# A change to a kernel

A Trainium2 kernel in raw Bass. Each change is traced through the code before it is run; then its result is given, and at the end why.

## The inputs

From the reference program:

~~~python
D_MODEL = 1024
BATCH = 1
SEQ = 256
DEPTH = 2
M_HEADS = 4
M_HEAD_DIM = 256
M_WIDTH = M_HEADS * M_HEAD_DIM
M_CHUNK = 128
CONV_WIDTH = 5
ATT_SLOTS = 8
ATT_HEAD_DIM = 64
ATT_PATTERNS = ((128, 1), (512, 4), (2048, 16))
N_PATTERNS = 3
ATT_HEADS = ATT_SLOTS * N_PATTERNS
ATT_WIDTH = ATT_HEADS * ATT_HEAD_DIM
ATT_OUT = ATT_SLOTS * ATT_HEAD_DIM
D_FF = -(-8 * D_MODEL // (3 * 256)) * 256
DN_ALPHA = (2 * DEPTH) ** 0.25
DN_BETA = (8 * DEPTH) ** -0.25
LN_EPS = 1e-5
NEG = -1e30
IN_SECTIONS = (2 * M_WIDTH, M_WIDTH, M_WIDTH, 4 * M_HEADS, 3 * ATT_WIDTH, 2 * D_MODEL)
N_IN = sum(IN_SECTIONS)
SSM_HEAD_DIM = 64
SSM_HEADS = D_MODEL // SSM_HEAD_DIM
SSM_WIDTH = SSM_HEADS * SSM_HEAD_DIM
SSM_GROUPS = 2
SSM_STATE = 128
SSM_CONV = 7
SSM_CHUNK = 128
ATTN_HEAD_DIM = 64
ATTN_HEADS = D_MODEL // ATTN_HEAD_DIM
ATTN_KV_HEADS = ATTN_HEADS // 4
ATTN_WIDTH = ATTN_HEADS * ATTN_HEAD_DIM
KV_WIDTH = ATTN_KV_HEADS * ATTN_HEAD_DIM
WINDOW = 128
ATTN_BLOCK = 128
def setup_inputs(seed=0):
    out = dict(first_inputs(seed))
    for name, value in second_inputs(seed + 1).items():
        if name != "x":
            out[name + "_2"] = value
    return out
def setup_inputs(seed=0):
    import zlib
    import numpy as np
    out = dict(_drawn_inputs(seed))
    spreads = {}
    factors = {'conv_w': 3.649,
     'conv_b': 64.0,
     'gn_w': 32.603,
     'b_ada': 3.549,
     'conv_b_2': 3.745,
     'attn_sink_2': 8.0,
     'ffn_conv_b_2': 8.0}
    for name, (base, spread) in spreads.items():
        noise = np.random.default_rng([zlib.crc32(name.encode()), seed]).standard_normal(out[name].shape)
        drawn = base * np.exp(spread * noise) if base else spread * noise
        out[name] = __import__('jax').numpy.asarray(drawn.astype(out[name].dtype))
    for name, factor in factors.items():
        out[name] = (out[name] * factor).astype(out[name].dtype)
    return out
~~~

## The kernel

This version passes the check below. Parts that the changes do not touch are left out, as marked.

~~~python
from contextlib import ExitStack
import math
import numpy as np
import concourse.bass as bass
from concourse import mybir
F32 = mybir.dt.float32
F32R = mybir.dt.float32r
ACT = mybir.ActivationFunctionType
ALU = mybir.AluOpType
AX = mybir.AxisListType.X
P = 128
T = 256
TT = T // P
D = 1024
KT = D // P
# ... lines 16 to 37 left out
BANKS = 4
# ... lines 39 to 41 left out
V_CB = V_CW + TAPS1 * 2 * KT
V_GN = V_CB + 2 * KT
V_LN1G, V_LN1B, V_LN2G, V_LN2B = (V_GN + KT * n for n in range(1, 5))
V_QS = V_LN2B + KT
# ... lines 46 to 50 left out
def due(chunks, step):
    def until(n):
        return n + (AHEAD - 1 if chunks[n][0] in PROMPT else AHEAD) if n >= 0 else AHEAD - 1
    n = chunks.index(step)
# ... lines 55 to 67 left out
def plan_first():
# ... lines 69 to 76 left out
    plan = [("u", 0)]
    for i in range(8):
        plan += [("qk", i)] + [("gate", 0)] * (i == 0) + [("gate_rows", 0)] * (i == 5) + [plain[i], ("qk_silu", i)]
        plan += [("h", i)] * (i < 4) + [("gate_send", 0)] * (i == 3)
# ... lines 81 to 84 left out
    plan += interleave(heads, ada[:KT])
# ... lines 86 to 95 left out
    plan += interleave(att, ada[KT:3 * KT // 2])
    plan += [("wa", 0), ("wa", 1), ("wb", 0), ("wb", 1), ("wa", 2), ("wa", 3)]
    plan += [("wo", i) for i in range(4)] + [("ln", 0), ("u", 1)]
    for i in range(FP + 1):
        if i < FP:
            plan += [("w1", i), ("w3", i)] + [("h", 4)] * (i == 0)
        if i >= 1:
            plan += [("w2", i - 1)]
        if i < 4:
            plan += [ada[3 * KT // 2 + i]]
        if 2 <= i < 2 + KT:
            plan += [("ada_next", i - 2)]
    return plan + [("ln", 1)]
PROMPT = ("o", "gbr", "xbc", "ak2", "av2", "aq2", "z", "wo2")
# ... lines 110 to 124 left out
def first_block(nc, ctx, A, hT, k):
    def sb(name, shape, dtype=F32):
        return ctx.enter_context(nc.sbuf_tensor(name, shape, dtype))
    def sem(name):
        return ctx.enter_context(nc.semaphore(name))
    ones_d, ident, eps, one = k["ones_d"], k["ident"], k["eps"], k["one"]
    vsum = k["vsum"]
    PB, MB = k["PB"], k["MB"]
# ... lines 133 to 151 left out
    scale = column("head_scale", [P, TT, 2], 128)
# ... lines 153 to 164 left out
    ctx.enter_context(nc.sbuf_tensor("area1", [P, (106 * KB + 512 + area - nc.sbuf_base) // 4], F32))
    def place(name, shape, at, dtype=F32):
        shift = 0 if at < 60 else 128 if name.startswith("uP") else 512 if at >= 76 else 0
        return nc.alloc_sbuf_tensor_at(name, shape, dtype, offset=area + at * KB + shift)
# ... lines 169 to 194 left out
    S = place("S", [P, 2, 2, 2 * T], 76)
# ... lines 196 to 204 left out
    sth = [cth, cacc]
    s_landed = [sem(f"weights_landed{i}") for i in range(RING)]
    s_used = sem("weights_used")
# ... lines 208 to 281 left out
    NB = [MB, PB]
    def local(step):
        kind, N = step
# ... lines 285 to 291 left out
        return (kind, N) in HELD1 or kind == "wa" and N % 4 == 3
# ... lines 293 to 295 left out
    def done(step):
        return 2 * MAIN1.index(step) + 2
    def turn(step):
        return ROTATED1.index(step) % BANKS
    def taken(step):
        kind, N, l, i = local(step)
# ... lines 302 to 306 left out
    def rests(step, half):
        return 2 * MAIN1.index(step) + half + 1
    def raw_half(step, half):
        return raw[:, CHUNKS1.index(step) % RING, half * HALF:(half + 1) * HALF]
    def part(w, step, half):
        return w[:, MAIN1.index(step) % SPLIT, half * HALF:(half + 1) * HALF]
    def subtract(eng, step, half):
        eng.wait_ge(s_hi, 2 * MAIN1.index(step) + half + 1)
# ... lines 315 to 322 left out
    def await_raw(sp, c):
        last = CHUNKS1[c]
        if last[0] in MODULATION:
            sp.wait_ge(s_ada, ADAS.index(last) + 1)
# ... lines 327 to 346 left out
    k.update(place=place, cen=cen, sq=sq, rstd=rstd, lnv=lnv, fold=fold, vecs=vecs, zc=zc, await_raw=await_raw,
             load_raw=load_raw, load_gates=load_gates, round_first=round_first, rest_first=rest_first,
             modulations=(s_ada, len(ADAS)), products=(s_used, 2 * len(MAIN1)), last_var=(s_var, 2 * DEPTH),
             wgates=(wgate, wgate_hi, wgate_lo), s_scaled=s_scaled, rstd1=rstd, turned=(s_hm, MH * DEPTH))
# ... lines 351 to 365 left out
    def tensor(pe):
# ... lines 367 to 369 left out
        def bank(step):
            n = ROTATED1.index(step)
            if n >= BANKS:
                pe.wait_ge(*taken(ROTATED1[n - BANKS]))
            return PB[n % BANKS]
# ... lines 375 to 389 left out
        def project_first(step, x, ready, idle=0):
# ... lines 391 to 393 left out
            slot = MAIN1.index(step) % SPLIT
# ... lines 395 to 403 left out
        def project_tokens(step, x):
            out = bank(step)
            split(step, 1)
            slot = MAIN1.index(step) % SPLIT
# ... lines 408 to 608 left out
    def scalar(act):
# ... lines 610 to 617 left out
        def round_weights(n, halves=(0, 1)):
# ... lines 619 to 621 left out
            c = CHUNKS1.index(step)
            act.wait_ge(s_landed[c % RING], 16 * (c // RING + 1))
            for half in halves:
# ... lines 625 to 627 left out
        for step in PLAN1:
# ... lines 629 to 649 left out
            elif kind == "gate_rows":
# ... lines 651 to 654 left out
                link(act.activation(lsg[:], lsg[:], ACT.Exp, scale=-1.0))
                act.activation(lsg[:], lsg[:], ACT.Ln, bias=one[0:MH, :]).then_inc(s_lsg, 1)
            elif kind == "qk":
# ... lines 658 to 660 left out
                for half in range(2):
                    tile = 2 * i + half
                    act.activation(sth[i % 2][:, half, :], PB[b][:, half * T:(half + 1) * T], ACT.Identity,
                                   scale=conv_w(l, pad, tile), bias=vecs[:, l, V_CB + tile:V_CB + tile + 1])
                act.activation(zc[:, i % 2, :, pad:pad + T], PB[b][:].rearrange("p (a t) -> p a t", a=2),
                               ACT.Copy).then_inc(s_zc, 1)
            elif kind == "qk_silu":
                act.wait_ge(s_cacc, N + 1)
                act.activation(qkT[:, 2 * i:2 * i + 2, :], sth[i % 2][:], ACT.Silu).then_inc(s_qk, 1)
# ... lines 670 to 673 left out
            elif kind == "v":
                b = result(step)
                for tt in range(TT):
                    ins = act.activation(vM[:, tt, i * T:(i + 1) * T], PB[b][:, tt * T:(tt + 1) * T], ACT.Copy,
                                         accum_out=vsum[:, tt, i, 1:2])
                ins.then_inc(s_v, 1)
            elif kind in ("aq", "ak", "av"):
                b = result(step)
                n = {"aq": 0, "ak": 6, "av": 12}[kind] + i
                if kind == "av":
                    act.activation(vA[:, :, i * T:(i + 1) * T], PB[b][:].rearrange("p (a t) -> p a t", a=2),
                                   ACT.Copy).then_inc(s_qkv, 1)
                else:
                    for half in range(2):
                        dst = qkA[:, 2 * n + half, :].rearrange("p (j a b) -> p j a b", j=2, b=2)
                        src = regrouped(PB[b][:, half * T:(half + 1) * T])
                        scale = vecs[:, l, V_QS + 2 * n + half:V_QS + 2 * n + half + 1] if kind == "aq" else 1.0
                        ins = act.activation(dst, src, ACT.Identity, scale=scale)
# ... lines 692 to 700 left out
            elif kind == "ml_centre":
# ... lines 702 to 706 left out
                link(act.activation(lnq[:], spread[:], ACT.Ln, scale=1.0 / MD, bias=eps[:, 0:1]))
                link(act.activation(inv[:], lnq[:], ACT.Exp, scale=-0.5))
                for tt in range(TT):
                    ins = act.activation(htok[:, N % 2, tt, :], htok[:, N % 2, tt, :], ACT.Copy,
                                         scale=inv[:, tt:tt + 1])
                ins.then_inc(s_mw, 1)
            elif kind == "ml_turn":
                act.wait_ge(s_mt, N + 1)
                act.activation(hm[:, 2 * i:2 * i + 2, :], PB[turn(step)][:].rearrange("p (a t) -> p a t", a=2),
                               ACT.Copy).then_inc(s_hm, 1)
            elif kind in ("o_take", "gbr_take"):
# ... lines 718 to 723 left out
                act.activation(sth[n % 2][:], PB[b][:].rearrange("p (a t) -> p a t", a=2), ACT.Tanh,
                               scale=0.5).then_inc(s_tho, 1)
            elif kind == "hm_out":
                act.wait_ge(s_hp, N + 1)
                for kt in (2 * i, 2 * i + 1):
                    ins = act.activation(hm_hi[:, kt, :], hm[:, kt, :], ACT.Copy, scale=vecs[:, l, V_GN + kt:V_GN + kt + 1])
# ... lines 730 to 742 left out
            elif kind == "att_e":
                b = i % 2
                act.wait_ge(s_am, N + 1)
                link(act.activation(nmx[:, b, :], mx[:, b, :], ACT.Copy, scale=-1.0))
# ... lines 747 to 750 left out
            elif kind == "ln":
# ... lines 752 to 763 left out
                act.activation(rstd[:], lnv[:], ACT.Exp, scale=-0.5).then_inc(s_rstd, 1)
# ... lines 765 to 776 left out
            elif kind == "w1":
# ... lines 778 to 780 left out
                act.activation(sth[i % 2][:], PB[b][:].rearrange("p (a t) -> p a t", a=2), ACT.Silu)\
                   .then_inc(s_th, 1)
    def vector(dve):
# ... lines 784 to 791 left out
        def modulate(step):
            kind, N, l, i = local(step)
            n, c = ADAS.index(step) + 1, CHUNKS1.index(step)
            dve.wait_ge(s_landed[c % RING], 16 * (c // RING + 1))
            at, to = (V_ADA, mod) if kind == "ada" else (V_NEXT, mod1)
            for half in range(2):
                w = raw_half(step, half)
                dve.tensor_tensor_reduce(out=w, in0=w, in1=k["cact"][:], scale=1.0, scalar=0.0, op0=ALU.mult,
# ... lines 800 to 804 left out
        def rest_weights(n, halves=(0, 1)):
            if n < len(MAIN1):
                first = CHUNKS1.index(MAIN1[n - 1]) + 1 if n else 0
                for c in range(first, CHUNKS1.index(MAIN1[n])) if 1 in halves else ():
                    modulate(CHUNKS1[c])
                for half in halves:
                    subtract(dve, MAIN1[n], half)
        def halves(ap):
            return ap.rearrange("p (a t) -> p a t", a=2)
# ... lines 814 to 820 left out
        for step in PLAN1:
# ... lines 822 to 879 left out
            elif kind == "qk":
                dve.wait_ge(s_zc, N + 1)
                conv = sth[i % 2]
# ... lines 883 to 914 left out
            elif kind == "ml_centre":
# ... lines 916 to 919 left out
                sums = PB[turn(("ml_values", N))][:, 0:TT * 4].rearrange("p (a d c) -> p a d c", a=TT, d=2)
                link(dve.scalar_tensor_tensor(out=scale[:], in0=sums[:, :, :, 0], scalar=-1.0, in1=ecol[:, :, :, i],
                                              op0=ALU.mult, op1=ALU.max))
                link(dve.tensor_tensor(scale[:], scale[:], sums[:, :, :, 0], ALU.max))
                link(dve.reciprocal(scale[:], scale[:]))
                dve.scalar_tensor_tensor(out=means[:], in0=sums[:, :, :, 1], scalar=1.0 / MD, in1=scale[:],
# ... lines 926 to 928 left out
                for tt in range(TT):
                    dve.wait_ge(s_mv, 2 * N + tt + 1)
                    ins = dve.tensor_scalar(htok[:, N % 2, tt, :], MB[2 + tt][:, MD:2 * MD], scale[:, tt, 1:2],
# ... lines 932 to 936 left out
                for tt in range(TT):
                    ins = dve.scalar_tensor_tensor(out=htok[:, N % 2, tt, :], in0=MB[2 + tt][:, 0:MD],
                                                   scalar=scale[:, tt, 0:1], in1=htok[:, N % 2, tt, :],
# ... lines 940 to 943 left out
            elif kind in ("o_take", "gbr_take"):
                n = i if kind == "o_take" else 4 + i
                dve.wait_ge(s_tho, 12 * l + n + 1)
                th = sth[n % 2]
# ... lines 948 to 962 left out
            elif kind == "att_s":
# ... lines 964 to 968 left out
                for odd in range(2):
                    for g in range(NPAT):
                        at, width = (0, T) if g == 0 else (T + (g - 1) * P, P)
                        table = j * T if g == 0 else 2 * T + (g - 1) * P
                        ins = dve.tensor_tensor_reduce(
                            out=S[:, b, odd, at:at + width], in0=MB[odd][:, at:at + width],
                            in1=dist[:, table:table + width], scale=slope(g, 2 * pair + odd), scalar=NEG,
# ... lines 976 to 991 left out
            elif kind == "wa" and i < 2:
                b = result(step)
                dve.tensor_tensor(mix[:, 2 * i:2 * i + 2, :], halves(PB[b][:]), gab[:, 2 * i:2 * i + 2, :],
                                  ALU.mult).then_inc(s_mix, 1)
            elif kind == "wb" and i == 0:
                dve.wait_ge(s_used, done(step))
                dve.wait_ge(s_mix, 6 * l + 2)
                for n in range(2):
                    f = 2 * n
                    link(dve.tensor_tensor(sth[n][:], halves(MB[n][:]), gab[:, KT + f:KT + f + 2, :], ALU.mult))
                    ins = dve.tensor_tensor(mix[:, f:f + 2, :], mix[:, f:f + 2, :], sth[n][:], ALU.add)
# ... lines 1003 to 1007 left out
            elif kind == "wb":
                dve.wait_ge(s_used, done(step))
                for n in range(2):
                    f = 4 + 2 * n
                    ins = dve.tensor_tensor(mix[:, f:f + 2, :], halves(MB[2 + n][:]), gab[:, KT + f:KT + f + 2, :], ALU.mult)
                ins.then_inc(s_mix, 1)
                dve.wait_ge(s_mix, 6 * l + 4)
            elif kind == "wa":
                b = result(step)
                pair = slice(2 * i, 2 * i + 2)
                link(dve.tensor_tensor(sth[i % 2][:], halves(PB[b][:]), gab[:, pair, :], ALU.mult))
                dve.tensor_tensor(mix[:, pair, :], mix[:, pair, :], sth[i % 2][:], ALU.add).then_inc(s_mix, 1)
# ... lines 1020 to 1026 left out
            elif kind == "wo":
                b = result(step)
                for half in range(2):
                    kt = 2 * i + half
                    dve.scalar_tensor_tensor(out=hT[:, kt, :], in0=PB[b][:, half * T:(half + 1) * T],
# ... lines 1032 to 1067 left out
            elif kind == "w3":
                b = result(step)
                dve.wait_ge(s_th, N + 1)
                if N:
                    dve.wait_ge(s_hidh, N)
                dve.tensor_tensor(hf[:], sth[i % 2][:], halves(PB[b][:]), ALU.mult).then_inc(s_hf, 1)
                dve.wait_ge(s_hf, N + 1)
                dve.wait_ge(s_hidh, N + 1)
                dve.tensor_tensor(hid_lo[:, 2 * i:2 * i + 2, :], hf[:], hid_hi[:, 2 * i:2 * i + 2, :].bitcast(F32),
                                  ALU.subtract).then_inc(s_hid, 1)
                dve.wait_ge(s_hid, N + 1)
    def gpsimd(pool):
        pool.wait_ge(k["s_rowd"], 16)
        for l in range(DEPTH):
            pool.wait_ge(s_u, 16 * l + 8)
            for to, x in ((uP_hi, u_hi), (uP_lo, u_lo)):
                for kt in range(KT):
                    ins = pool.tensor_copy(to[:, kt, :].rearrange("p (j a b) -> p j a b", j=2, b=2),
                                           regrouped(x[:, kt, :]))
            ins.then_inc(s_uP, 1)
    return {"sync": sync, "tensor": tensor, "scalar": scalar, "vector": vector, "gpsimd": gpsimd}
SH, SP, SG, SN = 16, 64, 2, 128
TAPS2, TAPS_FF = 7, 3
XBC = 12
AH, KV = 16, 4
WINDOW = 128
BUCKETS, MAX_DIST = 32, 128
RMS_EPS = 1e-6
V2_N1 = 0
V2_CW = V2_N1 + KT
V2_CB = V2_CW + TAPS2 * XBC
V2_D = V2_CB + XBC
V2_SN = V2_D + KT
V2_N2 = V2_SN + KT
V2_FW = V2_N2 + KT
V2_FB = V2_FW + TAPS_FF * FT
V2_SINK = V2_FB + FT
# ... lines 1105 to 1111 stand in the diff
COUNT2 = {"rms": 2, "dt": 1, "dt_rows": 1, "xbc": XBC // 2, "dt_columns": 1, "cb": 1, "ak2": 1, "av2": 1, "aq2": 4, "z": 4,
          "x_turn": 4, "ssd_decay": SH, "ssd_weights": SH, "ssd_values": SH // 2, "ssd_gate": SH // 2, "group_norm": 2, "att2_s": PAIRS, "att2_e": PAIRS, "att2_p": PAIRS, "att2_t": PAIRS, "att2_v": PAIRS, "wo2": 8, "wo2_rest": 8, "wo2_tail": 8, "wo2_rest_tail": 8,
# ... lines 1114 to 1120 stand in the diff
    plan += [("group_norm", "Gg".index(word)) if word in "Gg" else (kinds[word[0]], int(word[1:])) for word in SSD + ATT2]
    plan += [("rms", 1)]
    for i in range(FP + 1):
        if i < FP:
            plan += [("wg", i), ("wu", i)]
# ... lines 1126 to 1131 stand in the diff
MAIN2 = [s for s in CHUNKS2 if s[0] != "xbc" and s not in [("wg", FP * l) for l in range(DEPTH)]]
HELD2 = [("wd", FP * l + FP - 1) for l in range(DEPTH - 1)]
ROTATED2 = [s for s in PLAN2 if s[0] in WEIGHTED2 and s[0] not in ("wo2", "wd") or s[0] in ("group_norm", "rms") and s[1] % 2 == 0]
ROTATED2.append(("rms", 2 * DEPTH))
RAW0 = len(CHUNKS1) % RING
ENDS = {"hi": 2 * len(MAIN1), "lo_dve": 2 * len(MAIN1), "used": 2 * len(MAIN1), "u": 16 * DEPTH, "uf": 16 * DEPTH,
        "uh": 16 * DEPTH, "hid": DEPTH * FP, "hidh": DEPTH * FP, "hf": DEPTH * FP, "th": DEPTH * FP, "zc": 8 * DEPTH,
        "cacc": 8 * DEPTH, "asc": 2 * SLOTS * DEPTH, "am": SLOTS * DEPTH, "ae": SLOTS * DEPTH, "an": SLOTS * DEPTH, "at": 2 * SLOTS * DEPTH, "pt": 2 * SLOTS * DEPTH, "av": 2 * SLOTS * DEPTH,
        "o": SLOTS * DEPTH, "oh": SLOTS * DEPTH, "var": 2 * DEPTH, "rstd": 2 * DEPTH, "small": 32, "one": DEPTH,
        "gw_hi": DEPTH, "gw_lo": DEPTH, "pre": 16 * DEPTH}
XBC_ORDER = [i for kind, i in plan_second() if kind == "xbc"]
def slot2(c):
    return (c + RAW0) % RING
def landed2(c):
    return 16 * ((len(CHUNKS1) + c) // RING + 1)
def second_block(nc, ctx, A, hT, k):
    def sb(name, shape, dtype=F32):
        at = free[0]
        free[0] = at + -(-4 * math.prod(shape[1:]) // 32) * 32
        return nc.alloc_sbuf_tensor_at(name, shape, dtype, offset=at)
    def parked(name, shape):
        at = spare[0]
        spare[0] = at + -(-4 * math.prod(shape[1:]) // 32) * 32
        return nc.alloc_sbuf_tensor_at(name, shape, F32, offset=at)
    def sem(name):
        return ctx.enter_context(nc.semaphore(name))
    ones_d, ones_g, ident, eps, one = k["ones_d"], k["ones_m"], k["ident"], k["eps2"], k["one"]
    free, spare = [k["base"]], [k["cact_at"]]
    PB, MB = k["PB"], k["MB"]
    raw, w_hi, w_lo, u_hi, u_lo, weights_at = (k[n] for n in ("raw", "w_hi", "w_lo", "u_hi", "u_lo", "weights_at"))
    vec = parked("vec2", [P, DEPTH, V2_END])
    wdt = parked("wdt", [P, DEPTH, KT, 2 * SH])
    alog = parked("alog", [SH, DEPTH, 2])
    bdt = parked("bdt", [2 * SH, DEPTH])
    final = parked("final_weight", [P, KT])
    rstd = sb("rstd2", [P, T])
    lnv = sb("lnv2", [P, T])
    pad, padf = TAPS2 // 2, TAPS_FF // 2
    zc = sb("zc2", [P, 2, 2, T + 2 * pad])
    zf = sb("zf", [P, 2, 2, T + 2 * padf])
    cacc = sb("cacc2", [P, 2, T])
    cth = sb("cth2", [P, 2, T])
    aexp = sb("aexp", [SH, 2])
    cols = nc.alloc_sbuf_tensor_at("cols", [P, 2, TT, 2, SH], F32, offset=k["ones1_at"])
    band = sb("band", [P, AH, 3 * P])
    mx = sb("mx2", [P, ABUF, 2, 2])
    nmx = sb("nmx2", [P, ABUF, 2, 2])
    es = sb("es", [P, ABUF, 2, 2])
    den = sb("den2", [P, ABUF, 2, 2])
    sel_r = sb("sel_r", [3 * SH, SH], F32R)
    area = behind(weights_at, free[0], 64)
    def place(name, shape, at, dtype=F32):
        return nc.alloc_sbuf_tensor_at(name, shape, dtype, offset=area + at * KB)
    xbc = place("xbc", [P, XBC, T], 0)
    xtok = [place("xtok_fwd", [P, TT, D], 12), place("xtok_bwd", [P, TT, D], 26)]
    cbm = place("cbm", [P, SG, 3 * T], 20)
    tri = place("tri", [P, 3 * T], 74)
    W = place("W2", [P, WBUF, 3 * T], 37)
    dtr = place("dtr", [SH, 2, T], 43)
    spl = place("spl", [SH, 2, T], 45)
    dflat = place("dt_flat", [2 * SH, T], 45)
    acum = place("acum", [SH, 2, T], 47)
    one16 = place("one16", [SH, T], 49)
# ... lines 1195 to 1207 stand in the diff
    S = place("S2", [P, ABUF, 2, 2, T], 12)
    PT = place("PT2", [P, 2, 4, P], 42)
    sqn = place("sqn", [P, KT, T], 0)
    uf = place("uf", [P, KT, T], 58)
    uw = place("u_unscaled", [P, KT, T], 66)
    hid_hi = place("hid2_hi", [P, FT, T], 0, F32R)
    hid_lo = place("hid2_lo", [P, FT, T], 22, F32R)
    hf = place("hf2", [P, 2, T], 44)
    sems = k["sems"]
    (s_hi, s_lo_dve, s_used, s_u, s_uf, s_uh, s_hid, s_hidh, s_hf, s_th, s_zc, s_cacc, s_asc, s_am, s_ae, s_an,
     s_at, s_pt, s_av, s_o, s_oh, s_var, s_rstd, s_small, s_landed, s_dve, s_act, s_one16, s_dw_hi, s_dw_lo, s_x) = (
        sems[n] for n in ("s_hi", "s_lo_dve", "s_used", "s_u", "s_uf", "s_uh", "s_hid", "s_hidh", "s_hf", "s_th",
        "s_zc", "s_cacc", "s_asc", "s_am", "s_ae", "s_an", "s_at", "s_pt", "s_av", "s_o", "s_oh", "s_var",
        "s_rstd", "s_small", "s_landed", "s_dve", "s_act", "s_one", "s_gw_hi", "s_gw_lo", "s_pre"))
    s_const = sem("constants2_ready")
    s_yf = sem("ssd_norm_float_ready")
    s_yh = sem("ssd_norm_rounded")
    s_bandd = sem("bias_band_landed")
    s_tri = sem("triangle_landed")
    s_sq = sem("rms_squares_ready")
    s_sq0 = sem("first_rms_squares_ready")
    s_uw = sem("unscaled_u_ready")
    s_ahead = sem("first_chunk_scaled")
    s_sum0 = sem("first_rms_input_ready")
    s_bank = sem("output2_bank_done")
    s_dt = sem("dt_projected")
    s_dtb = sem("dt_biased")
    s_dtd = sem("dt_rows_landed")
    s_sp = sem("softplus_part_ready")
    s_ac = sem("decay_rows_ready")
    s_ach = sem("decay_rows_rounded")
    s_acl = sem("decay_rows_rest")
    s_colt = sem("decay_columns_turned")
    s_col = sem("decay_columns_ready")
    s_xbc = sem("conv2_ready")
    s_cb = sem("cb_done")
    s_cbm = sem("cb_masked")
    s_xt = sem("x_turned")
    s_xtok = sem("x_tokens_ready")
    s_bc = sem("decay_spread")
    s_ex = sem("decay_exponents_ready")
    s_ee = sem("decay_exps_ready")
    s_w = sem("ssd_weights_ready")
    s_y = sem("ssd_values_done")
    s_yT = sem("ssd_output_ready")
    s_zth = sem("z_tanh_ready")
    s_zs = sem("z_silu_ready")
    s_yg = sem("ssd_gated")
    s_ysq = sem("ssd_squares_ready")
    s_yvar = sem("ssd_mean_done")
    s_yrs = sem("ssd_rstd_ready")
    s_yn = sem("ssd_normalised")
    s_k = sem("keys_ready")
    s_v = sem("values_ready")
    s_q = sem("queries_ready")
    s_zf = sem("ff_conv_input_ready")
    s_fc = sem("ff_conv_sum_ready")
    sth = [cth, cacc]
    PIECES = [(0, 0, 0, T), (0, 1, P, T), (1, 0, 0, P), (1, 1, 0, T)]
    PLACE = [0, T, T + P, 2 * T]
    def local(step):
        kind, N = step
        return kind, N, *divmod(N, COUNT2[kind])
    def held(l, i):
        return [CHUNKS2.index(("wu", FP * l))] if i == 1 else ()
    def rounded_at(step):
        later = [("wu", FP * l) for l in range(DEPTH)]
# ... lines 1275 to 1281 stand in the diff
        return 2 * CHUNKS2.index(step) + 2
    def rests(step, half):
        return 2 * MAIN2.index(step) + half + 1
    def raw_half(step, half):
        return raw[:, slot2(CHUNKS2.index(step)), half * HALF:(half + 1) * HALF]
    def part(w, step, half):
        return w[:, MAIN2.index(step) % SPLIT, half * HALF:(half + 1) * HALF]
    def subtract(eng, step, half):
        eng.wait_ge(s_hi, ENDS["hi"] + 2 * MAIN2.index(step) + half + 1)
        eng.tensor_tensor(part(w_lo, step, half), raw_half(step, half), part(w_hi, step, half).bitcast(F32),
                          ALU.subtract).then_inc(s_lo_dve, 1)
    def turn(step):
        return ROTATED2.index(step) % BANKS
    def taken(step):
        kind, N, l, i = local(step)
        if kind == "xbc":
            return s_zc, ENDS["zc"] + 6 * l + XBC_ORDER.index(i) + 1
        return {"rms": (s_rstd, ENDS["rstd"] + N + 1), "group_norm": (s_yrs, N + 1), "ak2": (s_k, l + 1), "av2": (s_v, l + 1), "aq2": (s_q, N + 1), "z": (s_zs, N + 1),
                "wg": (s_zf, N + 1), "wu": (s_hf, ENDS["hf"] + N + 1)}[kind]
    def sync(sp):
        sp.wait_ge(*k["modulations"])
        sp.dma_start(vec[:], A["vec2"]).then_inc(s_small, 16)
        sp.dma_start(wdt[:], A["wdt"]).then_inc(s_small, 16)
        sp.dma_start(alog[:], A["alog"]).then_inc(s_small, 16)
        sp.dma_start(bdt[:], A["bdt"]).then_inc(s_small, 16)
        sp.dma_start(final[:], A["final"]).then_inc(s_small, 16)
        for c in range(len(CHUNKS2)):
            if c < RING:
                k["await_raw"](sp, len(CHUNKS1) - RING + c)
            if c == RING:
                sp.wait_ge(*k["last_var"])
                sp.dma_start(tri[:], A["tri"]).then_inc(s_tri, 16)
            if c >= RING:
                last = CHUNKS2[c - RING]
                if last not in MAIN2:
                    sp.wait_ge(s_used, ENDS["used"] + done(last))
                else:
                    sp.wait_ge(s_lo_dve, ENDS["lo_dve"] + rests(last, 1))
            sp.dma_start(raw[:, slot2(c), :], A["stream2"][c]).then_inc(s_landed[slot2(c)], 16)
            if CHUNKS2[c][0] == "wg" and CHUNKS2[c][1] in [FP * l + 2 for l in range(DEPTH - 1)]:
                sp.wait_ge(s_o, ENDS["o"] + SH // 2 * (CHUNKS2[c][1] // FP + 1))
# ... lines 1323 to 1327 left out
    def tensor(pe):
# ... lines 1329 to 1331 left out
        def bank(step):
            n = ROTATED2.index(step)
            if n >= BANKS:
                pe.wait_ge(*taken(ROTATED2[n - BANKS]))
            return PB[n % BANKS]
# ... lines 1337 to 1349 left out
        def project_unsplit(step, x):
            out, c = bank(step), CHUNKS2.index(step)
# ... lines 1352 to 1358 left out
        def project_unsplit_first(step, x, ready):
            out, c = bank(step), CHUNKS2.index(step)
# ... lines 1361 to 1370 left out
        def project_ahead(step, norm, sums):
            out, c = bank(step), CHUNKS2.index(step)
# ... lines 1373 to 1392 left out
        def project_first(step, x, ready):
            out = bank(step)
            split(step, 1)
            slot = MAIN2.index(step) % SPLIT
# ... lines 1397 to 1406 left out
        def accumulate(step, banks, x, tile, first, last, halves=(0, 1), tiles=range(KT)):
            for kt in halves:
# ... lines 1409 to 1439 left out
        def attention_scores(l, n):
# ... lines 1441 to 1448 left out
            for a in range(2):
                for odd in range(2):
                    lo = 64 * odd
                    m = pe.matmul(MB[odd][:, a * T:(a + 1) * T], qT[lo:lo + 64, 2 * kv + a, j * P:(j + 1) * P],
# ... lines 1453 to 1480 left out
        for step in PLAN2:
            kind, N, l, i = local(step)
            if kind == "rms":
                sums = bank(step) if N == 0 else PB[turn(step)] if i == 0 else MB[0]
                project_ahead(("xbc", 6 * l + XBC_ORDER[0]) if i == 0 else ("wg", FP * l), N, sums)
# ... lines 1486 to 1491 left out
            elif kind == "dt_columns":
# ... lines 1493 to 1499 left out
            elif kind == "xbc":
# ... lines 1501 to 1506 left out
            elif kind == "av2":
                out = bank(step)
                split(step, 1)
                slot = MAIN2.index(step) % SPLIT
# ... lines 1511 to 1517 left out
            elif kind == "cb":
                pe.wait_ge(s_xbc, 6 * l + 2)
                for g in range(SG):
                    for s in range(TT):
                        m = pe.matmul(MB[g][:, s * T:(s + 1) * T], xbc[:, KT + g, s * P:(s + 1) * P],
                                      xbc[:, KT + SG + g, :], start=True, stop=True)
                m.then_inc(s_cb, 1)
            elif kind == "x_turn":
                pe.wait_ge(s_xbc, 6 * l + 6)
# ... lines 1527 to 1531 left out
                for b in range(4):
                    m = pe.transpose(MB[2 + i % 2][:, b * P:(b + 1) * P], xbc[:, t0 + b, tt * P:(tt + 1) * P], ident[:])
# ... lines 1534 to 1571 left out
            elif kind in ("wo2", "wo2_rest", "wo2_tail", "wo2_rest_tail"):
# ... lines 1573 to 1578 left out
                if i == 7:
                    accumulate_last(step, PB, (o_hi, o_lo), 2 * (i % 4), 2 * l + 1)
                else:
                    accumulate(("wo2", N), PB, (y_hi, y_lo) if i < 4 else (o_hi, o_lo), 2 * (i % 4), i == 0, False,
# ... lines 1583 to 1597 left out
    def scalar(act):
# ... lines 1599 to 1606 left out
        def round_weights(n, halves=(0, 1)):
            if n >= len(CHUNKS2) or CHUNKS2[n] not in MAIN2:
                return
            act.wait_ge(s_landed[slot2(n)], landed2(n))
            main = MAIN2.index(CHUNKS2[n])
            for half in halves:
# ... lines 1613 to 1616 left out
                act.activation(part(w_hi, CHUNKS2[n], half), raw_half(CHUNKS2[n], half), ACT.Copy).then_inc(s_hi, 1)
        def halves(ap):
            return ap.rearrange("p (a t) -> p a t", a=2)
        def centre_tap(out, x, l, weight, bias):
            for half in range(2):
                ins = act.activation(out[:, half, :], x[:, half, :], ACT.Identity, scale=column(l, weight + half),
                                     bias=column(l, bias + half))
            return ins
        for step in PLAN2:
            kind, N, l, i = local(step)
            if step in CHUNKS2:
                for n in rounded_at(step):
                    round_weights(n)
            if kind == "rms":
# ... lines 1631 to 1641 left out
                out = PB[turn(step)] if i == 0 else MB[0]
                link(act.activation(lnv[:], out[:, 0:T], ACT.Ln, bias=eps[:, 0:1]))
                act.activation(rstd[:], lnv[:], ACT.Exp, scale=-0.5).then_inc(s_rstd, 1)
# ... lines 1645 to 1656 left out
            elif kind == "dt_rows":
                act.wait_ge(s_dtd, 32 * l + 32)
                act.preload_act_table_set(LOG_EXP)
                link(act.activation(aexp[:], alog[:, l], ACT.Exp))
                link(act.activation(spl[:], dtr[:], ACT.Abs))
                link(act.activation(spl[:], spl[:], ACT.Exp, scale=-1.0))
                act.activation(spl[:], spl[:], ACT.Ln, bias=one[0:SH, :]).then_inc(s_sp, 1)
            elif kind == "xbc":
                b, n = result(step), 6 * l + XBC_ORDER.index(i)
                if n >= 2:
                    act.wait_ge(s_xbc, n - 1)
                if i == XBC_ORDER[0]:
                    act.wait_ge(s_ahead, 2 * l + 1)
                    centre_tap(sth[n % 2], zc[:, n % 2, :, pad:pad + T], l, V2_CW + pad * XBC + 2 * i, V2_CB + 2 * i)\
                        .then_inc(s_zc, 1)
                else:
                    centre_tap(sth[n % 2], halves(PB[b][:]), l, V2_CW + pad * XBC + 2 * i, V2_CB + 2 * i)
                    act.activation(zc[:, n % 2, :, pad:pad + T], halves(PB[b][:]), ACT.Copy).then_inc(s_zc, 1)
                for c in rounded_behind(l, i):
                    round_weights(c)
                act.wait_ge(s_cacc, ENDS["cacc"] + n + 1)
                act.activation(xbc[:, 2 * i:2 * i + 2, :], sth[n % 2][:], ACT.Silu).then_inc(s_xbc, 1)
            elif kind == "ak2":
                b = result(step)
                act.wait_ge(s_cbm, l + 1)
                for half in range(2):
                    for lo in (0, 64):
                        ins = act.activation(kT[lo:lo + 64, half::2, :], halves(PB[b][64 * half:64 * half + 64, :]),
                                             ACT.Copy)
                ins.then_inc(s_k, 1)
            elif kind == "av2":
                b = result(step)
                act.activation(vA[:], halves(PB[b][:]), ACT.Copy).then_inc(s_v, 1)
            elif kind == "aq2":
                b = result(step)
                dst = qT[:, 2 * i:2 * i + 2, :].rearrange("p a (j t) -> p (a j) t", t=P)[:, :, ::-1]
                act.activation(dst, PB[b][:].rearrange("p (a t) -> p a t", t=P), ACT.Copy, scale=0.125)\
# ... lines 1694 to 1704 stand in the diff
                act.activation(ac_hi, acum[:], ACT.Copy).then_inc(s_ach, 1)
            elif kind == "ssd_decay":
                act.wait_ge(s_ex, SH * l + i + 1)
                act.activation(W[:, i % WBUF, :], W[:, i % WBUF, :], ACT.Exp).then_inc(s_ee, 1)
            elif kind == "ssd_gate":
                act.wait_ge(s_yg, KT * l + i + 1)
                act.activation(sq[:, i, :], yT[:, i, :], ACT.Square).then_inc(s_ysq, 1)
            elif kind == "group_norm":
                act.wait_ge(s_yvar, N + 1)
                if i == 0:
                    act.preload_act_table_set(LOG_EXP)
                out = PB[turn(step)] if i == 0 else MB[2]
                link(act.activation(grs[:, i, :], out[:, 0:T], ACT.Ln, bias=eps[:, 0:1]))
                act.activation(grs[:, i, :], grs[:, i, :], ACT.Exp, scale=-0.5).then_inc(s_yrs, 1)
                for n in range(2):
                    pair = slice(4 * i + 2 * n, 4 * i + 2 * n + 2)
                    act.wait_ge(s_yf, 2 * N + n + 1)
                    act.activation(y_hi[:, pair, :], yT[:, pair, :], ACT.Copy).then_inc(s_yh, 1)
            elif kind == "att2_t":
                for odd in (1, 0):
                    act.wait_ge(s_at, ENDS["at"] + 2 * N + 2 - odd)
                    if N:
                        act.wait_ge(s_av, ENDS["av"] + 2 * N)
                    act.activation(PT[:, odd].rearrange("p a b -> p (a b)"), MB[2 + odd][:], ACT.Copy).then_inc(s_pt, 1)
            elif kind == "att2_v":
                kv, j = divmod(i, 2)
                act.wait_ge(s_av, ENDS["av"] + 2 * N + 2)
                act.activation(o_hi[:, 2 * kv:2 * kv + 2, j * P:(j + 1) * P][:, :, ::-1],
                               halves(MB[2][:, 0:2 * P]), ACT.Copy).then_inc(s_oh, 1)
            elif kind == "att2_e":
                b = i % ABUF
                act.wait_ge(s_am, ENDS["am"] + N + 1)
                act.activation(es[:, b], es[:, b], ACT.Exp)
                for odd in range(2):
                    for a in range(2):
                        ins = act.activation(S[:, b, odd, a, :], S[:, b, odd, a, :], ACT.Exp,
                                             bias=nmx[:, b, odd, a:a + 1], accum_out=den[:, b, odd, a:a + 1])
                ins.then_inc(s_ae, 1)
            elif kind == "wg":
# ... lines 1744 to 1746 left out
                if i == 0:
                    act.wait_ge(s_ahead, 2 * l + 2)
                    centre_tap(sth[0], zf[:, 0, :, padf:padf + T], l, V2_FW + padf * FT, V2_FB).then_inc(s_zf, 1)
                else:
                    centre_tap(sth[i % 2], halves(PB[b][:]), l, V2_FW + padf * FT + 2 * i, V2_FB + 2 * i)
                    act.activation(zf[:, i % 2, :, padf:padf + T], halves(PB[b][:]), ACT.Copy).then_inc(s_zf, 1)
            elif kind == "wu":
                act.wait_ge(s_fc, N + 1)
                act.activation(sth[i % 2][:], sth[i % 2][:], ACT.Silu).then_inc(s_th, 1)
                act.wait_ge(s_hf, ENDS["hf"] + N + 1)
                act.activation(hid_hi[:, 2 * i:2 * i + 2, :], hf[:], ACT.Copy).then_inc(s_hidh, 1)
    def vector(dve):
# ... lines 1759 to 1780 left out
        def rest_weights(n, halves=(0, 1)):
            if n < len(CHUNKS2) and CHUNKS2[n] in MAIN2:
                for half in halves:
                    subtract(dve, CHUNKS2[n], half)
        def spread(ap):
            return ap.rearrange("p (o t) -> p o t", o=1).to_broadcast([P, 2, T])
        def scale_ahead(step, to):
            dve.wait_ge(s_used, ENDS["used"] + done(step))
            dve.tensor_tensor(to, two(PB[turn(step)][:]), spread(rstd[:]), ALU.mult).then_inc(s_ahead, 1)
# ... lines 1790 to 1815 left out
        for step in PLAN2:
            kind, N, l, i = local(step)
            if step in CHUNKS2:
# ... lines 1819 to 1849 left out
                link(dve.tensor_tensor(dflat[:], MB[1][0:2 * SH, 0:T], rstd[0:2 * SH, :], ALU.mult))
                dve.tensor_scalar(dflat[:], dflat[:], bdt[:, l:l + 1], None, ALU.add).then_inc(s_dtb, 1)
            elif kind == "dt_rows":
                dve.wait_ge(s_dtd, 32 * l + 32)
                dve.wait_ge(s_sp, l + 1)
                link(dve.scalar_tensor_tensor(out=dtr[:], in0=dtr[:], scalar=0.0, in1=spl[:], op0=ALU.max, op1=ALU.add))
                for d in range(2):
                    ins = dve.tensor_scalar(spl[:, d, :], dtr[:, d, :], aexp[:, d:d + 1], -1.0, ALU.mult, ALU.mult)
                link(ins)
                dve.wait_ge(s_one16, ENDS["one"] + 2 * l + 2)
                for d, way in ((0, slice(None)), (1, slice(None, None, -1))):
                    ins = dve.tensor_tensor_scan(acum[:, d, way], one16[:], spl[:, d, way], 0.0, ALU.mult, ALU.add)
                ins.then_inc(s_ac, 1)
            elif kind == "dt_columns":
                dve.wait_ge(s_colt, l + 1)
                dve.tensor_copy(cols[:].rearrange("p a b c d -> p (a b c d)"), MB[3][:, 0:8 * SH]).then_inc(s_col, 1)
                dve.wait_ge(s_ach, l + 2)
                dve.tensor_tensor(ac_lo, acum[:], ac_hi.bitcast(F32), ALU.subtract).then_inc(s_acl, 1)
            elif kind == "xbc":
                n = 6 * l + XBC_ORDER.index(i)
                if i == XBC_ORDER[0]:
                    scale_ahead(step, zc[:, n % 2, :, pad:pad + T])
                dve.wait_ge(s_zc, ENDS["zc"] + n + 1)
                convolve(l, sth[n % 2], zc[:, n % 2], V2_CW, 2 * i, TAPS2, XBC).then_inc(s_cacc, 1)
                for c in rounded_behind(l, i):
                    rest_weights(c)
                dve.wait_ge(s_cacc, ENDS["cacc"] + n + 1)
            elif kind == "cb":
                dve.wait_ge(s_cb, l + 1)
                dve.wait_ge(s_tri, 16 * l + 16)
                for g in range(SG):
                    for (d, s, t0, t1), at in zip(PIECES, PLACE):
                        ins = dve.tensor_tensor(cbm[:, g, at:at + t1 - t0], MB[g][:, s * T + t0:s * T + t1],
                                                tri[:, at:at + t1 - t0], ALU.mult)
                ins.then_inc(s_cbm, 1)
                dve.wait_ge(s_cbm, l + 1)
# ... lines 1886 to 1892 stand in the diff
                    dve.wait_ge(s_col, l + 1)
                dve.wait_ge(s_xt, N + 1)
                for d in range(2):
                    to = xtok[d][:, i // 2, i % 2 * 512:i % 2 * 512 + 512].rearrange("p (h c) -> p h c", c=SP)
                    dt = cols[:, 1, i // 2, d, i % 2 * 8:i % 2 * 8 + 8].rearrange("p (h o) -> p h o", o=1)
                    ins = dve.tensor_tensor(to, MB[2 + i % 2][:].rearrange("p (h c) -> p h c", c=SP),
                                            dt.to_broadcast([P, 8, SP]), ALU.mult)
                ins.then_inc(s_xtok, 1)
            elif kind == "ssd_decay":
                dve.wait_ge(s_bc, SH * l + i + 1)
                if i >= WBUF:
                    dve.wait_ge(s_y, SH * l + 2 * ((i - WBUF) // 2) + 2)
                for (d, s, t0, t1), at in zip(PIECES, PLACE):
                    ins = dve.tensor_scalar(W[:, i % WBUF, at:at + t1 - t0], MB[i % 2][:, d * T + t0:d * T + t1],
                                            cols[:, 0, s, d, i:i + 1], 0.0, ALU.subtract, ALU.min)
                ins.then_inc(s_ex, 1)
            elif kind == "ssd_weights":
                dve.wait_ge(s_ee, SH * l + i + 1)
                w = W[:, i % WBUF, :]
                dve.tensor_tensor(w, w, cbm[:, i // (SH // SG), :], ALU.mult).then_inc(s_w, 1)
            elif kind == "ssd_gate":
                dve.wait_ge(s_y, SH * l + 2 * i + 2)
                dve.scalar_tensor_tensor(out=yT[:, i, :], in0=xbc[:, i, :], scalar=column(l, V2_D + i),
                                         in1=MB[2 + i % 2][:, 0:T], op0=ALU.mult, op1=ALU.add).then_inc(s_yT, 1)
                dve.wait_ge(s_yT, KT * l + i + 1)
                dve.wait_ge(s_zs, 4 * l + i // 2 + 1)
                dve.scalar_tensor_tensor(out=yT[:, i, :], in0=zs[:, i, :], scalar=0.5, in1=yT[:, i, :],
                                         op0=ALU.mult, op1=ALU.mult).then_inc(s_yg, 1)
            elif kind == "group_norm":
                dve.wait_ge(s_yg, 4 * N + 4)
                dve.wait_ge(s_yrs, N + 1)
                for n in range(2):
                    for kt in range(4 * i + 2 * n, 4 * i + 2 * n + 2):
                        ins = dve.scalar_tensor_tensor(out=yT[:, kt, :], in0=yT[:, kt, :], scalar=column(l, V2_SN + kt),
                                                       in1=grs[:, i, :], op0=ALU.mult, op1=ALU.mult)
                    ins.then_inc(s_yf, 1)
                for n in range(2):
                    pair = slice(4 * i + 2 * n, 4 * i + 2 * n + 2)
                    dve.wait_ge(s_yh, 2 * N + n + 1)
                    dve.tensor_tensor(y_lo[:, pair, :], yT[:, pair, :], y_hi[:, pair, :].bitcast(F32),
                                      ALU.subtract).then_inc(s_yn, 1)
            elif kind == "att2_s":
# ... lines 1935 to 1942 left out
                for odd in range(2):
                    for a in range(2):
                        ins = dve.tensor_tensor_reduce(out=S[:, b, odd, a, :], in0=MB[odd][:, a * T:(a + 1) * T],
                                                       in1=band[:, 4 * kv + odd + 2 * a, at:at + T], scale=1.0,
# ... lines 1947 to 1966 left out
            elif kind == "wo2" and i == 7:
                for n in range(4):
# ... lines 1969 to 1972 left out
                    add(2 * l + 1, n, PB[n])
                dve.wait_ge(s_x, ENDS["pre"] + 8 * l + 4)
            elif kind == "wg":
# ... lines 1976 to 1978 left out
                convolve(l, sth[i % 2], zf[:, i % 2], V2_FW, 2 * i, TAPS_FF, FT).then_inc(s_fc, 1)
            elif kind == "wu":
# ... lines 1981 to 1985 left out
                dve.tensor_tensor(hf[:], sth[i % 2][:], two(PB[b][:]), ALU.mult).then_inc(s_hf, 1)
# ... lines 1987 to 2000 left out
    k.update(last_bank=PB[ROTATED2.index(("rms", 2 * DEPTH)) % BANKS], sqn=sqn, y=uf, rstd2=rstd, lnv2=lnv, final=final, s_sq=s_sq)
    return {"sync": sync, "tensor": tensor, "scalar": scalar, "vector": vector, "gpsimd": gpsimd}
def epilogue(nc, ctx, A, hT, k):
    def sem(name):
        return ctx.enter_context(nc.semaphore(name))
# ... lines 2006 to 2021 left out
    def scalar(act):
# ... lines 2023 to 2030 left out
        act.activation(rstd[:], lnv[:], ACT.Exp, scale=-0.5).then_inc(s_rstd, 1)
# ... lines 2032 to 2039 left out
def prologue(nc, ctx, A, hT, k):
    def sem(name):
        return ctx.enter_context(nc.semaphore(name))
    place, cen, sq, rstd, lnv, fold, vecs, zc = (
        k[n] for n in ("place", "cen", "sq", "rstd", "lnv", "fold", "vecs", "zc"))
# ... lines 2045 to 2058 left out
    psum = k["PB"]
    wgate, wgate_hi, wgate_lo = k["wgates"]
    k.update(s_rowc=s_rowc, s_rowd=s_rowd, bias_row=bias_row)
# ... lines 2062 to 2088 left out
    def scalar(act):
# ... lines 2090 to 2100 left out
        act.activation(rstd[:], lnv[:], ACT.Exp, scale=-0.5).then_inc(s_rstd, 1)
# ... lines 2102 to 2106 left out
    def vector(dve):
# ... lines 2108 to 2125 left out
        for i in range(KT):
# ... lines 2127 to 2131 left out
            for half in range(2):
                part = w[:, i, half * HALF:(half + 1) * HALF]
                dve.tensor_tensor_reduce(out=part, in0=part, in1=k["cact"][:], scale=1.0, scalar=0.0, op0=ALU.mult,
# ... lines 2135 to 2149 left out
def build(nc, A):
    with ExitStack() as ctx:
        def sb(name, shape, dtype=F32):
            return ctx.enter_context(nc.sbuf_tensor(name, shape, dtype))
# ... lines 2154 to 2157 left out
        k["PB"] = [ctx.enter_context(nc.psum_tensor(f"projected{i}", [P, 2 * T], F32)) for i in range(BANKS)]
        k["MB"] = [ctx.enter_context(nc.psum_tensor(f"mixed{i}", [P, 2 * T], F32)) for i in range(4)]
# ... lines 2160 to 2238 left out
def layout(inputs):
# ... lines 2240 to 2254 left out
    chunks2 = {"z": columns(w2[:, :, 0:1024]), "xbc": columns(w2[:, :, 1024:2560]), "aq2": columns(w2[:, :, 2592:3616]),
# ... lines 2256 to 2262 left out
    out = {
        "stream2": in_order(chunks2, CHUNKS2, COUNT2),
# ... lines 2265 to 2293 left out
~~~

## The check

Each version is built for the chip and then run in the instruction-level simulator with its race detector on. The run must end, and the outputs must be finite and agree with the reference within bounds. A version can fail by a data race, a semaphore race, a deadlock, NaN or inf, wrong values, a read of memory that it has not written, or a refusal by the build. The simulator fills memory that was never written with NaN and refuses most reads of bytes that still belong to an earlier tile. The race detector takes semaphore waits and drains, with what follows from them, as order. Queue order serves between TensorE's matmuls and transposes, except in the row-tile case below; on another engine it does not order a compute instruction's write after an earlier compute instruction's read, whatever the distance. It also counts as data races, when nothing orders them, two engines on one PSUM bank and 32-partition quadrant, reads included; two matmuls from different row tiles of one tiling mode into one bank and quadrant; and two Pool instructions in which different Q7 cores both read or both write the same 16 partitions, the cores being counted from each operand's start partition. A wait on an engine's compute instruction covers its earlier compute instructions. Most reads of SBUF or PSUM bytes last written under another tensor's name are refused, padding included.

## Change 1, to the kernel above

~~~diff
--- before.py
+++ after.py
@@ -1105,7 +1105,7 @@
 V2_END = V2_SINK + AH
 PAIRS = AH // 2
 AHEAD_OF_VALUES = 5
-SSD = """z0 z1 x0 x1 z2 x2 x3 D0 D1 W0 W1 z3 V0 D2 D3 W2 W3 k0 Y0 V1 D4 D5 W4 W5 l0 Y1 V2 D6 D7 W6 W7 q0 Y2 V3 D8 D9 W8 W9 q1 Y3
+SSD = """z1 z2 x0 x1 x2 x3 D0 D1 W0 W1 z3 V0 D2 D3 W2 W3 k0 Y0 V1 D4 D5 W4 W5 l0 Y1 V2 D6 D7 W6 W7 q0 Y2 V3 D8 D9 W8 W9 q1 Y3
 V4 D10 D11 W10 W11 G q2 Y4 V5 D12 D13 W12 W13 q3 Y5 V6 D14 D15 W14 W15 a0 Y6 b0""".split()
 ATT2 = """V7 s0 a1 c1 Y7 e0 s1 b1 d1 p0 g e1 s2 p1 t0 a2 v0 e2 c2 s3 p2 t1 b2 e3 v1 d2 s4 p3 t2 a3 e4 v2 c3 s5 p4 t3 b3 e5 v3 d3 s6 p5
 t4 a4 e6 v4 c4 s7 p6 t5 b4 d4 a5 e7 v5 c5 p7 t6 b5 d5 a6 v6 c6 t7 b6 v7 d6 a7""".split()
@@ -1114,7 +1114,7 @@
           "wg": FP, "wu": FP, "wd": FP, "add": 1}
 def plan_second():
     plan = [("rms", 0), ("xbc", 4), ("dt", 0), ("xbc", 5), ("dt_rows", 0), ("xbc", 0), ("cb", 0)]
-    plan += [("xbc", 1), ("dt_columns", 0), ("xbc", 2), ("xbc", 3)]
+    plan += [("xbc", 1), ("dt_columns", 0), ("z", 0), ("xbc", 2), ("xbc", 3)]
     kinds = {"z": "z", "x": "x_turn", "D": "ssd_decay", "W": "ssd_weights", "V": "ssd_values", "Y": "ssd_gate", "k": "ak2",
              "l": "av2", "q": "aq2", "s": "att2_s", "e": "att2_e", "p": "att2_p", "t": "att2_t", "v": "att2_v",
              "a": "wo2", "b": "wo2_rest", "c": "wo2_tail", "d": "wo2_rest_tail"}
@@ -1126,6 +1126,7 @@
         if i >= 1:
             plan += [("wd", i - 1)]
     return plan + [("add", 0)]
+Z_BEHIND = {0: 0, 2: 1, 3: 2}
 WEIGHTED2 = ("xbc", "ak2", "av2", "aq2", "z", "wo2", "wg", "wu", "wd")
 PLAN2 = [(kind, COUNT2[kind] * l + i) for l in range(DEPTH) for kind, i in plan_second()]
 CHUNKS2 = [s for s in PLAN2 if s[0] in WEIGHTED2]
@@ -1195,13 +1196,13 @@
     decay = place("decay", [3 * SH, 2, T], 34, F32R)
     ac_hi, ac_lo = decay[0:SH], decay[2 * SH:3 * SH]
     yT = place("yT", [P, KT, T], 50)
-    zs = place("zs", [P, KT, T], 58)
-    qT = place("qT2", [P, KT, T], 66)
+    zs = place("zs", [P, KT, T], 66)
+    qT = place("qT2", [P, KT, T], 58)
     kT = place("kT2", [P, KV, T], 74)
     vA = place("vA2", [P, TT, KV * 64], 78)
     sq = place("sq2", [P, KT, T], 0)
     grs = place("grs", [P, SG, T], 8)
-    y_hi = place("y_hi", [P, KT, T], 58, F32R)
+    y_hi = place("y_hi", [P, KT, T], 66, F32R)
     y_lo = place("y_lo", [P, KT, T], 50, F32R)
     o_hi = place("o2_hi", [P, KT, T], 26, F32R)
     o_lo = place("o2_lo", [P, KT, T], 34, F32R)
@@ -1275,7 +1276,7 @@
         return [n for n in due(CHUNKS2, step) if n < len(CHUNKS2) and step not in HELD2
                 and CHUNKS2[n] not in later and (CHUNKS2[n][0] != "z" or CHUNKS2[n][1] % 4 == 3)]
     def rounded_behind(l, i):
-        return [CHUNKS2.index(("z", 4 * l + i - 1))] if 1 <= i <= 3 else []
+        return [CHUNKS2.index(("z", 4 * l + Z_BEHIND[i]))] if i in Z_BEHIND else []
     def column(l, at):
         return vec[:, l, at:at + 1]
     def done(step):
@@ -1694,11 +1695,7 @@
                    .then_inc(s_q, 1)
             elif kind == "z":
                 b = result(step)
-                if i < 2:
-                    act.wait_ge(s_xbc, 6 * l + 6)
-                if N >= 2:
-                    act.wait_ge(s_zs, N - 1)
-                act.activation(sth[i % 2][:], halves(PB[b][:]), ACT.Tanh, scale=0.5).then_inc(s_zth, 1)
+                act.activation(zs[:, 2 * i:2 * i + 2, :], halves(PB[b][:]), ACT.Tanh, scale=0.5).then_inc(s_zth, 1)
             elif kind == "dt_columns":
                 act.wait_ge(s_one16, ENDS["one"] + 2 * l + 2)
                 act.wait_ge(s_ac, l + 1)
@@ -1886,7 +1883,7 @@
             elif kind == "z":
                 dve.wait_ge(s_zth, N + 1)
                 b = turn(step)
-                dve.scalar_tensor_tensor(out=zs[:, 2 * i:2 * i + 2, :], in0=sth[i % 2][:], scalar=1.0,
+                dve.scalar_tensor_tensor(out=zs[:, 2 * i:2 * i + 2, :], in0=zs[:, 2 * i:2 * i + 2, :], scalar=1.0,
                                          in1=two(PB[b][:]), op0=ALU.add, op1=ALU.mult).then_inc(s_zs, 1)
             elif kind == "x_turn":
                 if i == 0:
~~~

### Trace

1. The hunks, in order.
- `SSD` drops `z0`; `z1 z2` come before `x0 x1`, and `z3` stays. Semaphores s_used, s_zs, s_zth and the PB rotation are touched.
- `plan_second` puts `("z", 0)` between `("dt_columns", 0)` and `("xbc", 2)`. CHUNKS2, ROTATED2 and the DMA stream follow.
- `Z_BEHIND = {0: 0, 2: 1, 3: 2}` is added.
- `zs` and `y_hi` move from 58 to 66 KB, and `qT` from 66 to 58.
- `rounded_behind` uses the table: z0 behind xbc 0, z1 behind xbc 2, z2 behind xbc 3.
- ACT `z` writes Tanh into `zs` instead of `sth`; waits on s_xbc and s_zs go.
- DVE `z` reads `zs` in place.

2. Plan indices. Per layer the chunks become xbc4=0, xbc5=1, xbc0=2, xbc1=3, z0=4, xbc2=5, xbc3=6, z1=7, z2=8, z3=9. Before, xbc filled 0 to 5 and z0 was 6. XBC_ORDER is still [4,5,0,1,2,3]. Each of z0 to z3 occurs once, so COUNT2 for z still holds. `done` and `stream2` are both derived from CHUNKS2, so s_used counts and raw data follow the new order.

3. Does rounding stay in MAIN2 order? s_hi and s_lo_dve are counts by MAIN2 index, so z0, z1, z2, z3 must round in that order. z0 goes behind n=2, z1 behind n=4, z2 behind n=5. z3 comes through `rounded_at`, whose filter keeps only `% 4 == 3`. Its step depends on AHEAD, which is left out: z is in PROMPT, so a step at index n reaches n+AHEAD-1, and z3 (9) falls at index 10-AHEAD. With AHEAD 3 that is z1, after xbc 3. Only AHEAD 4 would put z3 at the start of xbc 3, before z2.

4. Can AHEAD be 4? Two halves of 1024 floats give 8 KB a chunk, so each SPLIT slot costs 16 KB for w_hi and w_lo. AHEAD cannot usefully exceed SPLIT, since a chunk rounded that far ahead would need the slot of a step not yet run. Four slots are 64 KB. With area1 at about 106.5 KB, hT at 8 and u_hi/u_lo at 16, that is about 194.5 KB before the raw ring, against roughly 208 KB usable. A ring of two already passes that. The order therefore appears to hold, with the constant itself unseen.

5. Raw ring for the earlier z0. ACT at xbc 0 (index 2) waits for chunk 4 to land. With a ring of three the sync queue needs chunk 1 (xbc5) used, which is past. z1 (7) at xbc 2 needs chunk 4's rests: DVE does those behind xbc 0, after s_hi from ACT. z2 (8) at xbc 3 needs chunk 5, xbc 2, already used. ACT rounds before `act.wait_ge(s_cacc, ENDS["cacc"] + n + 1)`, and DVE convolves before it subtracts, so neither holds the other. No cycle appears.

6. PB rotation, first layer: rms=0, xbc4=1, xbc5=2, xbc0=3, xbc1=4, z0=5, xbc2=6, xbc3=7, z1=8, z2=9. z0 takes bank 1 after `taken(xbc4)` on s_zc. z2 takes bank 1 again after z0's s_zs of 1. DVE raises that at step z0, before xbc 2. ACT reads z0's bank after s_used, and DVE reads it after `dve.wait_ge(s_zth, N + 1)`, so the two engines never share the bank unordered.

7. Is z0's input ready? The PE branch for z and the making of u_hi/u_lo are left out. The printed ACT and DVE branches for xbc contain no u rounding, so u is not made inside the xbc steps that z0 now overtakes.

8. What does z0's Tanh overwrite at 66..74 KB? `uw` was there. The visible use is `project_ahead` at rms, before z0 on PE. The Trainium skill's PSUM page states that matmuls start and complete in program order, so z0's s_used covers those reads. Any DVE read that makes `uf` from `uw` precedes u_lo, which PE needed for z0. `uf` is at 58..66 and is not touched by z0, so xbc 2 and 3 may still read it.

9. qT over `uf` at 58. aq2 writes after its own projection, and q0 stands well after xbc 3. PE's reads of `uf` are complete by then. ACT and DVE reads of it are chained through u_hi/u_lo and s_used. All eight qT rows are written by four aq2 steps before att2 reads them.

10. y_hi over zs. Both start at 66 with equal shapes. group_norm 0 writes y_hi[0:4] after s_yf from DVE, which follows `dve.wait_ge(s_yg, 4 * N + 4)`, hence gates 0 to 3. Gates 4 to 7 read zs[4:8], 70..74, untouched until group_norm 1. Then uw at rms 1 replaces y_hi: wo2 matmuls with y_hi precede `a7` on PE, and DVE's y_hi read reaches PE by s_yn. uf likewise replaces qT after the scores. 58..66 and 66..74 do not overlap each other, or yT (50..58) or kT (74).

11. Removed ACT waits. `s_xbc 6l+6` protected `sth`, which Silu had read; z no longer writes sth, which is needed, because z0 now falls between xbc 1 and xbc 2 while sth is live. Each xbc keeps `act.wait_ge(s_xbc, n - 1)`. The next sth writer after xbc 3 is wg 0, which waits s_ahead; PE's x_turn waited s_xbc 6l+6, and s_ahead descends from later PE work, so that order remains. ACT's Square over xbc at 0 KB waits s_yg, again behind PE and DVE. `s_zs, N - 1` guarded sth reuse only; each z now has its own zs pair.

12. In-place form: `zs[:, 2*i:2*i+2, :]` is [P,2,256] as in0 and out, with exact overlap, and one PSUM input, `two(PB[b][:])`. The VectorE limit of one PSUM tensor input is kept. The value is (tanh(z/2)+1)*z as before, later halved by the gate's 0.5. ssd_gate waits `4 * l + i // 2 + 1` on s_zs, met by z0..z3 in order. Layer 1's z0 write comes after that layer's uw, so stale gate reads from layer 0 are long ordered.

13. Weighing. No certain fault was found. The riskiest new access is the Tanh write into zs over uw before xbc 2 and 3; it is closed by `result(step)` on s_used behind PE order. The residual doubts are AHEAD and the hidden PE branch. The forecast is a pass.

Verdict before the run: it passes the check (chance of passing: 85 in 100).

### Result

The version passed the check. It also gave the right result on a Trainium2 chip.

## Why change 1 passed

A near version failed with a data race:

~~~text
RaceCondition: Single-core race (core 0)
WRITE(zs_131) without proper synchronization with prior op READ(uf_144) which is PE instruction #9076, but this WRITE is only synchronized with PE instructions through #9067.
Prior Instruction I-10758 :  PE Matmult out=[dt.float32@projected2_set+256:[[512, 128], [1, 256]]] in=[dt.float32@uf_144_set:[[2048, 128], [1, 256]], dt.float32@raw_set+5120:[[6144, 128], [1, 128]]] start_tensor_calc=True stop_tensor_calc=False tile_size=(128, 128) tile_position=(0, 0) 
[cut]
~~~

From that version to this one:

~~~diff
--- before.py
+++ after.py
@@ -1197,11 +1197,11 @@
     ac_hi, ac_lo = decay[0:SH], decay[2 * SH:3 * SH]
     yT = place("yT", [P, KT, T], 50)
-    zs = place("zs", [P, KT, T], 58)
-    qT = place("qT2", [P, KT, T], 66)
+    zs = place("zs", [P, KT, T], 66)
+    qT = place("qT2", [P, KT, T], 58)
     kT = place("kT2", [P, KV, T], 74)
     vA = place("vA2", [P, TT, KV * 64], 78)
     sq = place("sq2", [P, KT, T], 0)
     grs = place("grs", [P, SG, T], 8)
-    y_hi = place("y_hi", [P, KT, T], 58, F32R)
+    y_hi = place("y_hi", [P, KT, T], 66, F32R)
     y_lo = place("y_lo", [P, KT, T], 50, F32R)
     o_hi = place("o2_hi", [P, KT, T], 26, F32R)
~~~

The move of `("z", 0)` ahead of `("xbc", 2), ("xbc", 3)` could most easily have broken the zs write. Those two projections run after z0 on PE; their branch is left out, but by the near version's message they read `uf`, at 58 to 66 KB.

The near version differs only in placement, with `zs` at 58. Its message shows a `zs_131` write ordered behind PE only through #9067, while #9076 still reads `uf_144`.

#9076 writes the second half of `projected2`, from ring slot 2 (5120 = 2 × 2048 + 1024). Bank 2 fits xbc 2 (rotation index 6), so the pair is likely z0's Tanh, now written straight to `zs`, against xbc 2's projection. A wait on z0's own products cannot cover a matmul issued after them.

`zs = place("zs", [P, KT, T], 66)` removes the overlap. What lies there is `uw`. Its readers are in left-out lines, likely all before z0.

`qT` at 58 is safe because aq2 is projected after xbc 3, and a wait on an engine's compute instruction covers its earlier compute instructions. In the old plan z0 followed xbc 3, which kept `zs` safe at 58.

The rule, from the check: a wait on an engine's compute instruction covers its earlier compute instructions, not later ones. The chip run was right; no chip run of the near version is shown.

The trace in hindsight. Steps 8 and 9 decided it: "`uf` is at 58..66 and is not touched by z0, so xbc 2 and 3 may still read it" is exactly what the near version violates, and step 9 clears qT at 58.



Step 8's "visible use is `project_ahead`" rests on left-out lines, since that body and its operands are not printed. Step 7's making of u_hi/u_lo, and steps 3 and 4 on AHEAD and SPLIT, also rest on left-out lines or a guess. The message's raw row of 6144 = 3 × 2048 bears out the ring of three used in step 5.

The pass settles the doubt about rounding order and z0's input for this check.

To carry over. When a step is moved earlier on the tensor queue and its result lands directly in a placed buffer, list the matmuls it now overtakes and check that none reads an alias of that buffer. Its own completion wait does not cover them.
